# A change to a kernel

A Trainium2 kernel in raw Bass. Each change is traced through the code before it is run; then its result is given, and at the end why.

## The inputs

From the reference program:

~~~python
D_MODEL = 1024
BATCH = 1
SEQ = 512
DEPTH = 2
BLOCK = 128
NORM_EPS = 1e-6
SWA_WINDOW = 128
SWA_HEADS = 4
SWA_KV_HEADS = 2
SWA_HEAD_DIM = 64
CONV_WIDTH = 256
CONV_K = 3
MLA_HEADS = 4
MLA_Q_RANK = 256
MLA_KV_RANK = 128
MLA_NOPE_DIM = 64
MLA_ROPE_DIM = 32
MLA_V_DIM = 64
ROPE_THETA = 10000.0
SB_HEADS = 4
SB_HEAD_DIM = 64
GROUP_WIDTH = 256
N_GROUPS = 4
D_MIX = GROUP_WIDTH * N_GROUPS
A_Q = SWA_HEADS * SWA_HEAD_DIM
A_KV = SWA_KV_HEADS * SWA_HEAD_DIM
SB_W = SB_HEADS * SB_HEAD_DIM
IN_SIZES = (A_Q, A_KV, A_KV,
            CONV_WIDTH, CONV_WIDTH, CONV_WIDTH,
            MLA_Q_RANK, MLA_KV_RANK, MLA_ROPE_DIM,
            SB_W, SB_W, SB_W,
            D_MIX)
D_IN = int(sum(IN_SIZES))
SPLIT_IDX = [int(v) for v in np.cumsum(IN_SIZES)[:-1]]
GRID_W = 64
CTX_LEN = 256
HEAD_DIM = 64
ATTN_W = D_MODEL // 2
N_Q_HEADS = ATTN_W // HEAD_DIM
N_KV_HEADS = max(1, N_Q_HEADS // 4)
GQA_GROUP = N_Q_HEADS // N_KV_HEADS
KV_W = N_KV_HEADS * HEAD_DIM
Q0 = 0
def setup_inputs(seed=0):
    out = dict(first_inputs(seed))
    for name, value in second_inputs(seed + 1).items():
        if name != "x":
            out[name + "_2"] = value
    return out
def setup_inputs(seed=0):
    import zlib
    import numpy as np
    out = dict(_drawn_inputs(seed))
    spreads = {}
    factors = {'attn_sinks': 5.289,
     'conv_b': 8.0,
     'mla_q_norm': 5.051,
     'mla_kv_norm': 3.468,
     'ctx_2': 3.787,
     'g_pre_mix_2': 4.657,
     'g_post_mix_2': 4.634,
     'g_pre_ffn_2': 3.259,
     'g_post_ffn_2': 4.749,
     'g_q_2': 8.0,
     'g_k_2': 8.0,
     'b_hy_conv_2': 8.0,
     'hy_b1_2': 8.0,
     'hy_fr1_2': 8.0,
     'hy_b2_2': 7.226,
     'hy_fr2_2': 8.0,
     'b_ffn_conv_2': 8.0}
    for name, (base, spread) in spreads.items():
        noise = np.random.default_rng([zlib.crc32(name.encode()), seed]).standard_normal(out[name].shape)
        drawn = base * np.exp(spread * noise) if base else spread * noise
        out[name] = jnp.asarray(drawn.astype(out[name].dtype))
    for name, factor in factors.items():
        out[name] = (out[name] * factor).astype(out[name].dtype)
    return out
~~~

## The kernel

This version passes the check below. Parts that the changes do not touch are left out, as marked.

~~~python
from contextlib import ExitStack
import concourse.bass as bass
from concourse import mybir
from concourse.alu_op_type import AluOpType as ALU
F32 = mybir.dt.float32
I32 = mybir.dt.int32
F32R = mybir.dt.float32r
ACT = mybir.ActivationFunctionType
AX_X = mybir.AxisListType.X
P = 128
D = 1024
SBUF0 = 1152
# ... lines 13 to 16 left out
T = 512
# ... lines 18 to 29 left out
C_ONES, C_ID, C_END = 0, 128, 804
# ... lines 31 to 33 left out
LC = 256
Q_H, KV_H, H_D = 8, 2, 64
FK = 22
# ... lines 37 to 58 left out
    vt_ready=8, vt_copied=8, sc_ready=32, negmax=32, p_exp=32, p_norm=32, pt_ready=32, pt_copied=32,
    o_ready=32, o_copied=32, z_ready=16, z_ln=16, sp_done=16, sp_masked=16, wz_ready=16, a_exp=16,
    a_masked=16, sbo_ready=4, sbo_copied=4, conv_done=2, y_squared=8, y_summed=4, y_normed=8,
    gate_sig=8, gate_mul_a=4, gate_mul_b=4, y_ready=8, z_squared=KD, z_added=KD - 2, z_summed=1, zn_ready=KD, x_updated_a=4, x_updated_b=4,
    link_act=48, link_dve=94,
)
START = dict(x_updated_a=4, x_updated_b=4, sum_read=1, acc0_free=1, acc1_free=1, rot_ready=1, acc_ready=1, mod_used=1, z_added=1,
             w_lo_a=R1, w_lo_b=R1)
def counts2(blocks, queries_ctx):
    tiles = Q_H * blocks
    return dict(
        w2_hi=W2N, w2_lo_a=W2N, w2_lo_b=W2N, xh2=16, yh2=8, yl2_a=4, yl2_b=4, gt2=FK, gh2=FK,
        loaded2=16, loaded_f=48, tables_f=32, tables_h=32, md_ready=1, x2_squared=16, x2_summed=2, sum2_read=9, rstd2=9,
        xs2=16, xl2=16, acc2=80, acc2_0_free=40, acc2_1_free=40, down_used=20,
        hn_squared=5, hn_summed=5, hn_normed=5, turn_ready=5, hn_turned=5, v2_ready=blocks, v2_copied=blocks,
        flt_in=2, flt_arg=2, flt_sin=2, flt_h=blocks, flt_decayed=blocks, flt_sums=1, flt_abs=1, flt_norm=1,
# ... lines 75 to 81 stand in the diff
START2 = dict(g_ready=2, z2_added=1)
SHARED = dict(
    w2_hi="w_hi", w2_lo_a="w_lo_a", w2_lo_b="w_lo_b", xh2="xh_ready", yh2="yh_ready", yl2_a="yl_a", yl2_b="yl_b",
    acc2="acc_ready", sc2="sc_ready", neg2="negmax", pe2="p_exp", pn2="p_norm", pt2="pt_ready", pc2="pt_copied",
    o2="o_ready", oc2="o_copied", x2_updated_a="x_updated_a", x2_updated_b="x_updated_b")
def base2(name):
    one = SHARED.get(name)
    return START2.get(name, 0) + (DEPTH * PER1[one] + START.get(one, 0) if one else 0)
def freed(j):
    if j < 14:
        return "acc2", j + 1
    if j < 22:
        return "acc2", 20 + (j - 14) + 1
    if j < 22 + 2 * FK:
        return "acc2", 28 + (j - 22) + 1
# ... lines 97 to 104 left out
def build(nc, x_in, ctx_in, pos, w1, mla_w, p1, consts, consts2, cond, wmod, modp, w2, p2, tables, tabs_c, rope2, out):
    with ExitStack() as ctx:
        def sb(name, col, n, dt=F32):
            return nc.alloc_sbuf_tensor_at(name, [P, n], dt, offset=SBUF0 + 4 * col)
        ps_t = ctx.enter_context(nc.psum_tensor("banks", [P, 8 * 512], F32))
        ps = [ps_t[:, i * 512:(i + 1) * 512] for i in range(8)]
# ... lines 111 to 114 left out
        PC, PX = counts2(LC // P, True), counts2(NT, False)
        for name in ("w2_hi", "w2_lo_a", "w2_lo_b"):
            PC[name] = W2N + 2
        sm2 = {n: sm[SHARED[n]] if n in SHARED else ctx.enter_context(nc.semaphore(n)) for n in PX}
# ... lines 119 to 154 left out
        st_t = sb("st_t", 56536, 160)
# ... lines 156 to 164 left out
        X = [x_t[:, c * 512:(c + 1) * 512] for c in range(KD)]
# ... lines 166 to 170 left out
        Y = [y_t[:, c * 512:(c + 1) * 512] for c in range(KD)]
        Z = Y
# ... lines 173 to 178 left out
        VM_IN = [Y[4 + h] for h in range(M_H)]
        ROT = Y[7][64:96, :]
# ... lines 181 to 183 left out
        ones, bd, ident = cst[:, C_ONES:C_ONES + P], cst[:, C_BD:C_BD + P], cst[:, C_ID:C_ID + P]
# ... lines 185 to 189 left out
        KCS, VCS = vd_t[:, 0:2 * LC], vd_t[:, 2 * LC:4 * LC]
        KALL, VALL = kh_t[:, 0:768], kh_t[:, 768:1536]
# ... lines 192 to 195 left out
        def p2c(c, rows=slice(0, P)):
            return par2[rows, c:c + 1]
        def view2(is_ctx):
# ... lines 199 to 202 left out
            return dict(
                L=n, B=b, X=cut(big, KD, 8192) if is_ctx else X, XH=cut(xh_t, KD), XL=cut(xl_t, KD), Y=cut(y_t, KD), PX=cut(big, 8),
# ... lines 205 to 215 left out
                SPEC=[m_t[:, 2048 + i * 512:2560 + i * 512] for i in range(b)],
                TC=[TABC[:, i * n:(i + 1) * n] for i in range(b)], TS=[TABS[:, i * n:(i + 1) * n] for i in range(b)],
                COS=cs_t[:, 0:n], SIN=cs_t[:, 512:512 + n], ROT=v3_t[:, 0:n], SQ=[prob_t[:, i * n:(i + 1) * n] for i in range(4)],
                K=KCS[:, 0:LC] if is_ctx else KALL, KNEW=KCS[:, 0:LC] if is_ctx else KALL[:, LC:LC + T],
                V=[VCS[:, i * P:(i + 1) * P] for i in range(b)] if is_ctx else [VALL[:, i * P:(i + 1) * P] for i in range(6)],
                V0=0 if is_ctx else LC // P, W=LC if is_ctx else LC + T,
                tiles=[(i, j, half) for i in range(b) for j in range(4) for half in range(2)],
                which=1 if is_ctx else 0, RSTD=[RSTD[i][:, 0:n] for i in range(2)],
                PR=[prob_t[:, 0:768], prob_t[:, 768:1536]], PT=[v3_t[:, 0:768], v3_t[:, 768:1536]], first=0 if is_ctx else W2N + 2,
            )
        def at2_of(is_ctx, l):
            def at2(name, i):
                i += base2(name)
                return sm2[name], i if is_ctx else l * PX[name] + PC[name] + i
# ... lines 230 to 239 left out
        def tile(i):
            kind, h, b = TILES[i]
            qs = slice(b * P, (b + 1) * P)
            if kind == "a":
                kv, r = h // 2, slice(64 * (h // 2), 64 * (h // 2) + 64)
                k0 = max(b - 1, 0)
                mask = cst[:, C_CAUS:C_CAUS + P] if b == 0 else cst[:, C_CAUS:C_CAUS + 2 * P]
                return dict(q=H[AQ + h % 2][r, qs], k=H[AK][r, k0 * P:(b + 1) * P], n=b + 1 - k0, k0=k0, kind=kind,
                            v=lambda j: va_t[:, j * P + 64 * kv:j * P + 64 * kv + 64], h=h, b=b, y=Y[h // 2],
                            base=64 * (h % 2))
            return dict(q=QH[h][0:M_K, qs], k=KH[h][0:M_K, 0:(b + 1) * P], n=b + 1, k0=0, kind=kind,
                        v=lambda j: vm_t[:, j * 256 + 64 * h:j * 256 + 64 * h + 64], h=h, b=b, y=Y[4 + h // 2],
# ... lines 252 to 254 left out
        M_SCALE = float(M_K) ** -0.5
# ... lines 256 to 260 left out
        def _(sp):
# ... lines 262 to 299 left out
            def loads2(is_ctx, l):
# ... lines 301 to 314 left out
                if not is_ctx:
                    sp.wait_ge(*at2("x2_updated_a", 0))
                    sp.wait_ge(*at2("x2_updated_b", 0))
# ... lines 318 to 345 left out
            sp.wait_ge(*after_ctx("x2_updated_a", 8 * (1 + DEPTH)))
            sp.wait_ge(*after_ctx("x2_updated_b", 8 * (1 + DEPTH)))
# ... lines 348 to 350 left out
        def _(pe):
# ... lines 352 to 354 left out
            with pe.Fori(0, DEPTH) as l:
# ... lines 356 to 360 left out
                def sums(which, sem, count, squares):
                    pe.wait_ge(*at("sum_read", which))
                    for c, (waits, s) in enumerate(squares):
# ... lines 364 to 419 left out
                def values(b, n_v):
                    bank = ps[3 + b % 2]
# ... lines 422 to 424 left out
                    for i, c in enumerate((AV, DV, DV + 1)):
                        mm = pe.transpose(bank[:, i * P:(i + 1) * P], H[c][:, b * P:(b + 1) * P], ident)
# ... lines 427 to 431 left out
                for b in range(NT):
                    bank = ps[3 + b % 2]
# ... lines 434 to 436 left out
                    for h in range(M_H):
                        mm = pe.transpose(bank[:, h * 64:(h + 1) * 64], VM_IN[h][64:128, b * P:(b + 1) * P], cst[64:128, C_ID + 64:C_ID + 128])
                    mm.then_inc(sm["vt_ready"], 1)
                def scores(i):
                    t = tile(i)
                    if i == 0:
                        pe.wait_ge(*at("vt_copied", 8))
                    if t["kind"] == "m":
                        pe.wait_ge(*at("rot_ready", 5))
                        pe.wait_ge(*at("kr_copied", 4))
                    if i >= 2:
                        pe.wait_ge(*at("p_exp", i - 1))
                    w = t["n"] * P
                    bank = ps[3 + i % 2]
                    pe.matmul(bank[:, 0:w], t["q"], t["k"], start=True, stop=False)
                    if t["kind"] == "a" and t["n"] == 2:
                        pe.matmul(bank[:, 0:P], ident, cst[:, C_PREV:C_PREV + P], start=False, stop=False)
                    pe.matmul(bank[:, w - P:w], ident, cst[:, C_CAUS:C_CAUS + P], start=False, stop=True).then_inc(sm["sc_ready"], 1)
                def probs_t(i):
                    t = tile(i)
                    pe.wait_ge(*at("p_norm", i + 1))
                    if i >= 1:
                        pe.wait_ge(*at("pt_copied", i))
                    for j in range(t["n"]):
                        mm = pe.transpose(ps[5][:, j * P:(j + 1) * P], pr_t[:, (i % 2) * 512 + j * P:(i % 2) * 512 + (j + 1) * P], ident)
                    mm.then_inc(sm["pt_ready"], 1)
                def values_p(i):
                    t = tile(i)
                    pe.wait_ge(*at("pt_copied", i + 1))
                    if i >= 2:
                        pe.wait_ge(*at("o_copied", i - 1))
                    c = (i % 4) * P
                    for j in range(t["n"]):
                        mm = pe.matmul(ps[6][t["base"]:t["base"] + 64, c:c + P], t["v"](t["k0"] + j),
                                       pt_t[:, (i % 2) * 512 + j * P:(i % 2) * 512 + (j + 1) * P],
                                       start=j == 0, stop=j == t["n"] - 1)
                    mm.then_inc(sm["o_ready"], 1)
                rest = list(range(16, NH))
                for s in range(TN + 3):
                    if s < TN:
                        scores(s)
                    if 0 <= s - 2 < TN:
                        probs_t(s - 2)
                    if 0 <= s - 3 < TN:
                        values_p(s - 3)
# ... lines 482 to 484 left out
                    elif s in (3, 5, 7, 9):
# ... lines 486 to 489 left out
                def z_scores(u, bank, stop):
                    h, k = U[u]
                    r = slice(64 * (h % 2), 64 * (h % 2) + 64)
                    w = T - k * P
                    return pe.matmul(bank[:, 0:w], H[DK + h // 2][r, k * P:(k + 1) * P], H[DQ + h // 2][r, k * P:T],
# ... lines 495 to 535 left out
            def run2(is_ctx, l):
                at2, landed2, slot2 = at2_of(is_ctx, l)
                v = view2(is_ctx)
                n, B, Y2, PX2, TC, TS = v["L"], v["B"], v["Y"], v["PX"], v["TC"], v["TS"]
                tiles = v["tiles"]
# ... lines 541 to 543 left out
                def sum_begin(which):
                    pe.wait_ge(*at2("sum2_read", which))
# ... lines 546 to 568 left out
                def head_sum(i):
                    pe.wait_ge(*at2("hn_squared", i + 1))
                    sum_begin(1 + i)
                    pe.matmul(ps[2][:, 0:n], bd, v["SQ"][i % 4], start=True, stop=True).then_inc(sm2["hn_summed"], 1)
                def head_turn(i):
# ... lines 574 to 578 left out
                    src = v["KNEW"] if i == 0 else PX2[1 + i]
                    pe.matmul(ps[3][:, 0:n], cst[:, C_SW2:C_SW2 + P], src, start=True, stop=True).then_inc(sm2["turn_ready"], 1)
                sum_begin(0)
# ... lines 582 to 610 left out
                def spectrum(f):
# ... lines 612 to 615 left out
                    bank = ps[6 + f % 2]
                    for b in range(B):
                        pe.matmul(bank[:, 0:256], TC[b][:, f * P:(f + 1) * P], v["HP"][b], start=b == 0, stop=b == B - 1)
                    for b in range(B):
                        mm = pe.matmul(bank[:, 256:512], TS[b][:, f * P:(f + 1) * P], v["HM"][b], start=b == 0, stop=b == B - 1)
                    mm.then_inc(sm2["spec_ready"], 1)
                def values2():
                    for b in range(B):
                        pe.wait_ge(*at2("v2_copied", b - 1)) if b >= 2 else pe.wait_ge(*at2("flt_decayed", B))
                        pe.wait_ge(*at2("acc2_0_free", 1))
                        pe.sem_inc(waits_passed, 1)
                        pe.transpose(ps[4 + b % 2][:, 0:P], PX2[0][:, b * P:(b + 1) * P], ident).then_inc(sm2["v2_ready"], 1)
                def fourier_in():
                    pe.wait_ge(*at2("acc2_0_free", 4))
                    pe.wait_ge(*at2("acc2_1_free", 4))
                    for b in range(B):
                        bank = ps[6 + b % 2]
                        pe.wait_ge(*at2("four_copied", b - 1)) if b >= 2 else pe.wait_ge(*at2("spec_copied", B))
                        for i in range(2):
                            mm = pe.matmul(bank[:, i * 256:(i + 1) * 256], PX2[6 + i][:, b * P:(b + 1) * P], cst[:, C_FD:C_FD + 256],
# ... lines 636 to 645 left out
                    for step in between.get(j, []):
                        step()
                pe.wait_ge(*at2("tables_h", 32))
                pe.wait_ge(*at2("four_copied", B))
                for i in range(2):
                    dst = acc(14 + i)
                    for b in range(B):
                        pe.matmul(dst, v["FG"][b][:, i * 256:i * 256 + P], TC[b], start=b == 0, stop=False)
                        mm = pe.matmul(dst, v["FG"][b][:, i * 256 + P:(i + 1) * 256], TS[b], start=False, stop=b == B - 1)
                    mm.then_inc(sm2["acc2"], 1)
                pe.wait_ge(*at2("acc2_0_free", 8))
                pe.wait_ge(*at2("acc2_1_free", 8))
                for i in range(2):
                    dst = acc(16 + i)
                    for k in range(2):
# ... lines 661 to 711 stand in the diff
                    pe.wait_ge(*at2("ut_copied", b - 1)) if b >= 2 else pe.wait_ge(*at2("pe2", len(tiles)))
                    for i in range(2):
                        mm = pe.transpose(bank[:, i * P:(i + 1) * P], v["UC"][2 + i][:, b * P:(b + 1) * P], ident)
                    mm.then_inc(sm2["ut_ready"], 1)
                pe.wait_ge(tables_u[0 if is_ctx else 1], 32 if is_ctx else l * 32 + 32)
                pe.wait_ge(*at2("ut_copied", B))
                for f in range(B):
                    bank = ps[5 + f % 2]
                    if f >= 2:
                        pe.wait_ge(*at2("us_mul", f - 1))
                    for b in range(B):
                        pe.matmul(bank[:, 0:256], TC[b][:, f * P:(f + 1) * P], v["UT"][b], start=b == 0, stop=b == B - 1)
# ... lines 724 to 730 stand in the diff
                        pe.wait_ge(*at2("us_done", f + 1))
                        pe.matmul(dst, v["YR"][f][:, i * P:(i + 1) * P], TC[f], start=f == 0, stop=False)
                        mm = pe.matmul(dst, v["YI"][f][:, i * P:(i + 1) * P], TS[f], start=False, stop=f == B - 1)
                    mm.then_inc(sm2["acc2"], 1)
                def z_sum(which):
                    sum_begin((6, 8)[which])
                    pe.wait_ge(*at2("z2_added", (KD - 2) * (which + 1)))
                    pe.matmul(ps[2][:, 0:n], ones, v["ZSQ"][which][0], start=True, stop=False)
                    pe.wait_ge(*at2("z2_squared", KD * (which + 1)))
                    pe.matmul(ps[2][:, 0:n], ones, v["ZSQ"][which][KD - 1], start=False, stop=True).then_inc(sm2["z2_summed"], 1)
                for c in range(KD):
                    product3(20 + c, 14 + c, ("yh2", "yl2_a", "yl2_b", 0) if c == 0 else None)
                z_sum(0)
                sum_begin(7)
                for c in range(KD):
# ... lines 746 to 803 left out
            for j in range(2):
# ... lines 805 to 807 left out
                for k in range(KD):
                    pe.wait_ge(sk["kv_xl"], k + 1)
                    o = slice(k * P, (k + 1) * P)
# ... lines 811 to 817 left out
            for b in range(2):
                mm = pe.transpose(ps[3][:, b * P:(b + 1) * P], v["PX"][0][:, b * P:(b + 1) * P], ident)
# ... lines 820 to 823 left out
        def _(act):
# ... lines 825 to 830 left out
            with act.Fori(0, DEPTH) as l:
# ... lines 832 to 835 left out
                def rstd(which, sem, i, width, dst):
                    act.wait_ge(*at(sem, i))
                    nc.scalar.activation(dst, ps[2], ACT.Ln, bias=eps, scale=1.0 / width).then_inc(sm["sum_read"], 1)
                    act.wait_ge(*at("sum_read", which + 1))
                    nc.scalar.activation(dst, dst, ACT.Exp, scale=-0.5).then_inc(sm["rstd_ready"], 1)
                def w_high(j):
                    act.wait_ge(w_landed[j % R1], 16 * (l * (W1N // R1) + j // R1 + 1))
                    act.wait_ge(*at("acc_ready", product_of(j - 2) + 1 if j >= 2 else 0))
                    nc.scalar.activation(WH[j % 2], RING[j % R1], ACT.Copy).then_inc(sm["w_hi"], 1)
# ... lines 845 to 849 left out
                for c in range(KD):
                    act.wait_ge(*at("xs_ready", c + 1))
                    nc.scalar.activation(XH[c], H[c], ACT.Copy).then_inc(sm["xh_ready"], 1)
                w_high(1)
                def take(n, dst, scale=1.0, rows=slice(0, P), extra=None):
                    act.wait_ge(*at("acc_ready", n + 1))
                    nc.scalar.activation(dst, ps[n % 2][rows, :], ACT.Copy, scale=scale).then_inc(sm[f"acc{n % 2}_free"], 1)
# ... lines 857 to 871 left out
                for h in range(M_H):
                    act.wait_ge(*at("acc_ready", 17 + h))
                    nc.scalar.activation(QH[h][0:M_K, :], ps[h % 2][0:M_K, :], ACT.Copy).then_inc(sm["qc_in"], 1)
                    act.wait_ge(*at("qc_in", h + 1))
                    act.sem_inc(sm[f"acc{h % 2}_free"], 1)
                for h in range(M_H):
                    act.wait_ge(*at("acc_ready", 21 + h))
                    nc.scalar.activation(KH[h][0:64, :], ps[h % 2][0:64, :], ACT.Copy)
                    nc.scalar.activation(VM_IN[h][64:128, :], ps[h % 2][64:128, :], ACT.Copy).then_inc(sm["kvc_in"], 1)
# ... lines 881 to 883 left out
                for s in range(TN + 3):
                    if s < TN:
# ... lines 886 to 890 left out
                        nc.scalar.activation(pr_t[:, (s % 2) * 512:(s % 2) * 512 + w], ps[3 + s % 2][:, 0:w], ACT.Exp,
                                             bias=st_t[:, 32 + s:33 + s], scale=1.0 if t["kind"] == "a" else M_SCALE,
                                             accum_out=st_t[:, 64 + s:65 + s]).then_inc(sm["p_exp"], 1)
                        if t["kind"] == "a":
                            link(nc.scalar.activation(st_t[:, 128 + s:129 + s], pcol(P_SINK + t["h"]), ACT.Exp,
                                                      bias=st_t[:, 32 + s:33 + s]))
                    if 0 <= s - 2 < TN:
# ... lines 898 to 902 left out
                        nc.scalar.activation(pt_t[:, (i % 2) * 512:(i % 2) * 512 + w], ps[5][:, 0:w], ACT.Copy).then_inc(sm["pt_copied"], 1)
                    if s in (4, 5, 6, 7):
                        act.wait_ge(*at("rot_ready", 1))
                        nc.scalar.activation(KH[s - 4][64:96, :], KR[64:96, :], ACT.Copy).then_inc(sm["kr_copied"], 1)
# ... lines 907 to 912 left out
                def group_square(g):
# ... lines 914 to 916 left out
                    for i in range(2):
                        nc.scalar.activation(SQ[2 + i], Y[2 * g + i], ACT.Square).then_inc(sm["y_squared"], 1)
# ... lines 919 to 924 left out
                for u in range(len(U) + 1):
                    if u < len(U):
# ... lines 927 to 932 left out
                        link(nc.scalar.activation(lz, lz, ACT.Exp, scale=-1.0))
                        nc.scalar.activation(lz, lz, ACT.Ln, bias=one).then_inc(sm["z_ln"], 1)
                    if u >= 1:
# ... lines 936 to 940 left out
                        nc.scalar.activation(a_t[:, OFF[k]:OFF[k] + w], ps[5][:, 0:w], ACT.Exp).then_inc(sm["a_exp"], 1)
# ... lines 942 to 952 left out
                for c in range(KD):
                    act.wait_ge(*at("y_ready", c + 1))
                    nc.scalar.activation(XH[c], Y[c], ACT.Copy).then_inc(sm["yh_ready"], 1)
# ... lines 956 to 964 left out
            def run2(is_ctx, l):
                at2, landed2, slot2 = at2_of(is_ctx, l)
                v = view2(is_ctx)
                n, B, tiles, per = v["L"], v["B"], v["tiles"], PC if is_ctx else PX
                def rstd(which, sem, i, width, dst):
                    act.wait_ge(*at2(sem, i))
                    nc.scalar.activation(dst, ps[2][:, 0:n], ACT.Ln, bias=eps, scale=1.0 / width).then_inc(sm2["sum2_read"], 1)
                    act.wait_ge(*at2("sum2_read", which + 1))
                    nc.scalar.activation(dst, dst, ACT.Exp, scale=-0.5).then_inc(sm2["rstd2"], 1)
                def take(i, dst):
                    act.wait_ge(*at2("acc2", i + 1))
                    nc.scalar.activation(dst, ps[i % 2][:, 0:n], ACT.Copy).then_inc(sm2[f"acc2_{i % 2}_free"], 1)
                def pre_norm(which, r, shift):
                    for c in range(KD):
                        if which or not is_ctx:
                            act.wait_ge(*at2("x2_updated_b" if c % 2 else "x2_updated_a", 4 * which - 4 + c // 2 + 1))
# ... lines 981 to 984 left out
                    for c in range(KD):
                        act.wait_ge(*at2("xs2", 8 * which + c + 1))
                        nc.scalar.activation(v["XH"][c], v["H"][c], ACT.Identity, bias=md[:, shift + c:shift + c + 1]).then_inc(sm2["xh2"], 1)
                def w_high(j):
# ... lines 989 to 995 left out
                    nc.scalar.activation(WH[j % 2], slot2(j), ACT.Copy).then_inc(sm2["w2_hi"], 1)
# ... lines 997 to 1007 left out
                def head_rstd(i):
                    if i >= 2:
                        act.wait_ge(*at2("hn_normed", i - 1))
                    elif i == 0:
# ... lines 1012 to 1019 left out
                def spec_copy(f):
                    act.wait_ge(*at2("spec_ready", f + 1))
                    nc.scalar.activation(v["SPEC"][f], ps[6 + f % 2][:], ACT.Copy).then_inc(sm2["spec_copied"], 1)
                def conv_mid(i, c, dst):
                    act.wait_ge(*at2("acc2", i + 1))
                    nc.scalar.activation(dst, ps[i % 2][:, 0:n], ACT.Identity, bias=p2c(P_HCB + c), scale=p2c(P_HCW + 6 + c)).then_inc(sm2["conv_mid"], 1)
                between = {0: [lambda: filter_sin(0)], 1: [lambda: filter_sin(1), lambda: nc.scalar.preload_act_table_set(LNEXP), lambda: head_square(0)],
                           2: [lambda: head_square(1), filter_abs, lambda: head_rstd(0)], 3: [lambda: head_square(2)],
                           4: [lambda: spec_copy(0), lambda: head_square(3), lambda: head_rstd(1)],
                           5: [lambda: spec_copy(1), lambda: head_square(4), lambda: head_rstd(2)],
                           6: ([lambda: spec_copy(2)] if B > 2 else []) + [lambda: head_rstd(3)],
                           7: ([lambda: spec_copy(3)] if B > 2 else []) + [lambda: head_rstd(4)]}
                for j in range(14):
                    if j in (0, 2, 4, 6):
                        take(j, v["PX"][j])
                    if j >= 8:
                        conv_mid(j, j - 8, v["UC"][j - 8])
                    w_high(j + 2)
                    for step in between.get(j, []):
                        step()
# ... lines 1040 to 1060 stand in the diff
                        act.wait_ge(*at2("hy_out", c - 5))
                    nc.scalar.activation(v["XH"][c], v["Y"][c], ACT.Copy).then_inc(sm2["yh2"], 1)
                def z_square(which, i):
                    act.wait_ge(*at2("acc2", i + 1))
                    nc.scalar.activation(v["ZSQ"][which][i - (20, 72)[which]], ps[i % 2][:, 0:n], ACT.Square).then_inc(sm2["z2_squared"], 1)
                for c in range(KD):
                    z_square(0, 20 + c)
                    w_high(14 + c + 2)
                rstd(6, "z2_summed", 1, D, v["RSTD"][0])
                pre_norm(1, 7, SH2)
                nc.scalar.preload_act_table_set("sigmoid_and_others")
                with act.Fori(0, FK // 2) as g:
                    for q in range(4):
                        i = 28 + q
                        dst = (v["AG"] if q % 2 == 0 else v["AV"])[q // 2]
                        c = g * 2 + q // 2 + FK * (q % 2)
# ... lines 1077 to 1080 left out
                        nc.scalar.activation(dst, ps[i % 2][:, 0:n], ACT.Identity, bias=par2[:, bass.ds(P_FCB + c, 1)],
                                             scale=par2[:, bass.ds(P_FCW + 2 * FK + c, 1)]).then_inc(sm2["conv_mid"], 1)
                        sem, val = landed2(24 + q)
                        act.wait_ge(sem, g * 16 + val)
                        nc.scalar.activation(WH[q % 2], slot2(24 + q), ACT.Copy).then_inc(sm2["w2_hi"], 1)
                        if q % 2 == 1:
# ... lines 1087 to 1091 left out
                            nc.scalar.activation(gh_t[:, bass.ds((g * 2 + q // 2) * n, n)], v["SG"][q // 2], ACT.Copy).then_inc(sm2["gh2"], 1)
# ... lines 1093 to 1097 left out
                rstd(8, "z2_summed", 2, D, v["RSTD"][0])
# ... lines 1099 to 1102 left out
            for j in range(2):
                act.wait_ge(w_landed[(W2N + j) % R2], 16 * (DEPTH * W1N // R1 + (W2N + j) // R2 + 1))
                nc.scalar.activation(WH[j], RING2[(W2N + j) % R2], ACT.Copy).then_inc(sm2["w2_hi"], 1)
            for c in range(KD):
                act.wait_ge(*after_ctx("x2_updated_b" if c % 2 else "x2_updated_a", 4 + c // 2 + 1))
                nc.scalar.activation(v["H"][c], v["X"][c], ACT.Square).then_inc(sk["kv_squared"], 1)
            act.wait_ge(sk["kv_summed"], 1)
            nc.scalar.activation(v["RSTD"][0], ps[2][:, 0:LC], ACT.Ln, bias=eps, scale=1.0 / D).then_inc(sk["kv_link"], 1)
            act.wait_ge(sk["kv_link"], 1)
            nc.scalar.activation(v["RSTD"][0], v["RSTD"][0], ACT.Exp, scale=-0.5).then_inc(sk["kv_rstd"], 1)
            for c in range(KD):
                act.wait_ge(sk["kv_xs"], c + 1)
                nc.scalar.activation(v["XH"][c], v["H"][c], ACT.Identity, bias=md[:, SH1 + c:SH1 + c + 1]).then_inc(sk["kv_xh"], 1)
            act.wait_ge(sk["kv_acc"], 1)
            nc.scalar.activation(v["PX"][0], ps[0][:, 0:LC], ACT.Copy).then_inc(sk["kv_taken"], 1)
# ... lines 1118 to 1120 left out
            nc.scalar.activation(v["RSTD"][1], ps[2][:, 0:LC], ACT.Ln, bias=eps, scale=1.0 / 64).then_inc(sk["kv_link"], 1)
            act.wait_ge(sk["kv_link"], 2)
            nc.scalar.activation(v["RSTD"][1], v["RSTD"][1], ACT.Exp, scale=-0.5).then_inc(sk["kv_krstd"], 1)
# ... lines 1124 to 1126 left out
        def _(dve):
# ... lines 1128 to 1149 left out
            with dve.Fori(0, DEPTH) as l:
# ... lines 1151 to 1161 left out
                def modulation(i):
                    dve.wait_ge(mod_landed[i % RM], 16 * (l * (MODN // RM) + i // RM + 1))
                    for half in range(2):
                        for w in range(2):
                            col = 96 * half + 2 * i + w
                            dve.wait_ge(*at("mod_used", 4 * i + 2 * half + w))
                            nc.vector.tensor_tensor_reduce(out=mod_scratch, in0=MRING[i % RM][:, half * 512:(half + 1) * 512],
                                                           in1=cbc[:, w * D + half * 512:w * D + (half + 1) * 512], scale=1.0, scalar=0.0,
                                                           op0=ALU.mult, op1=ALU.add, accum_out=mtmp[:, col:col + 1]).then_inc(sm["mod_used"], 1)
# ... lines 1171 to 1177 left out
                def take(n, dst, scale=None):
                    dve.wait_ge(*at("acc_ready", n + 1))
                    if scale is None:
                        ins = nc.vector.tensor_copy(dst, ps[n % 2])
                    else:
                        ins = nc.vector.tensor_scalar(dst, ps[n % 2], scale, None, ALU.mult)
# ... lines 1184 to 1213 left out
                def short_conv(step):
# ... lines 1215 to 1217 left out
                    u, y = H[BC + i], Y[2 + i]
# ... lines 1219 to 1221 left out
                    elif step % 5 == 1:
                        link(nc.vector.tensor_scalar(y, u, w[2], pcol(P_CB + i), ALU.mult, ALU.add))
                    elif step % 5 == 2:
                        link(nc.vector.scalar_tensor_tensor(y[:, 1:T], u[:, 0:T - 1], w[1], y[:, 1:T], ALU.mult, ALU.add))
                    elif step % 5 == 3:
# ... lines 1227 to 1230 left out
                for s in range(TN + 4):
                    if s < TN:
                        t = tile(s)
                        w = t["n"] * P
                        mx, neg = st_t[:, s:s + 1], st_t[:, 32 + s:33 + s]
                        dve.wait_ge(*at("sc_ready", s + 1))
                        link(nc.vector.tensor_reduce(mx, ps[3 + s % 2][:, 0:w], AX_X, ALU.max))
# ... lines 1238 to 1241 left out
                    if 0 <= s - 1 < TN:
# ... lines 1243 to 1245 left out
                        den = st_t[:, 64 + i:65 + i]
                        inv = st_t[:, 96 + i:97 + i]
                        dve.wait_ge(*at("p_exp", i + 1))
                        if t["kind"] == "a":
                            dve.wait_ge(sm["link_act"], l * PER1["link_act"] + i + 1)
                            link(nc.vector.tensor_tensor(den, den, st_t[:, 128 + i:129 + i], ALU.add))
                        link(nc.vector.reciprocal(inv, den))
                        pr = pr_t[:, (i % 2) * 512:(i % 2) * 512 + w]
                        nc.vector.tensor_scalar(pr, pr, inv, None, ALU.mult).then_inc(sm["p_norm"], 1)
# ... lines 1255 to 1277 left out
                def group_norm(g):
                    dve.wait_ge(*at("rstd_ready", 4 + g))
                    for c in (2 * g, 2 * g + 1):
                        nc.vector.scalar_tensor_tensor(Y[c], Y[c], pcol(P_GRP + c), RSTD[g % 2], ALU.mult, ALU.mult).then_inc(sm["y_normed"], 1)
                U = units()
                for u in range(len(U) + 1):
# ... lines 1284 to 1291 left out
                    if u >= 1 and U[u - 1][1] == 0:
# ... lines 1293 to 1295 left out
                        nc.vector.tensor_copy(Y[6 + h // 2][base:base + 64, :], ps[6][base:base + 64, :]).then_inc(sm["sbo_copied"], 1)
# ... lines 1297 to 1303 left out
                for c in range(KD):
                    if c == 0:
                        dve.wait_ge(*at("y_normed", 6))
                    elif c == 6:
# ... lines 1308 to 1310 left out
                    nc.vector.tensor_tensor(Y[c], Y[c], H[GATE + c], ALU.mult).then_inc(sm["y_ready"], 1)
                x_low("yh_ready", "yl_b", Y)
# ... lines 1313 to 1336 left out
            def run2(is_ctx, l):
                at2, landed2, slot2 = at2_of(is_ctx, l)
                v = view2(is_ctx)
                n, B, tiles, per = v["L"], v["B"], v["tiles"], PC if is_ctx else PX
# ... lines 1341 to 1365 left out
                def filter_arg(i):
                    h, kk = v["H12"], v["ROT"][0:64, :]
                    b1, fr = (P_B1, P_FR1) if i == 0 else (P_B2, P_FR2)
                    rows = slice(0, 64)
# ... lines 1370 to 1387 left out
                def filter_inv():
                    dve.wait_ge(*at2("flt_norm", 1))
                    link(nc.vector.tensor_scalar(ninv[:], ps[3][:, 0:2], float(n), None, ALU.mult))
                    nc.vector.reciprocal(ninv[:], ninv[:]).then_inc(sm2["flt_inv"], 1)
# ... lines 1392 to 1404 left out
                def values2():
                    for b in range(B):
                        dve.wait_ge(*at2("v2_ready", b + 1))
                        nc.vector.tensor_copy(v["V"][v["V0"] + b], ps[4 + b % 2][:, 0:P]).then_inc(sm2["v2_copied"], 1)
# ... lines 1409 to 1417 left out
                    dve.sem_inc(sm2[f"acc2_{i % 2}_free"], 1)
                between = {0: [lambda: filter_arg(0)], 1: [lambda: filter_arg(1)], 2: [filter_decay, lambda: head_norm(0)],
                           3: [filter_inv], 4: [lambda: head_turn(0), lambda: head_norm(1)],
                           5: [values2, lambda: head_norm(2)], 6: [lambda: head_turn(1), lambda: head_norm(3)],
                           7: [lambda: head_turn(2), lambda: head_norm(4)],
                           8: [lambda: head_turn(3)], 9: [lambda: head_turn(4)], 10: [four_copy]}
                for j in range(14):
                    if j in (1, 3, 5, 7):
                        take(j, v["PX"][j])
                    if j >= 8:
                        conv_sides(j, (P_HCW + j - 8, P_HCW + 12 + j - 8), j - 8, v["UC"][j - 8])
                    w_low(j + 2)
                    for step in between.get(j, []):
                        step()
                for i in range(2):
# ... lines 1433 to 1461 stand in the diff
                for b in range(B):
                    dve.wait_ge(*at2("ut_ready", b + 1))
                    nc.vector.tensor_copy(v["UT"][b], ps[3 + b % 2][:, 0:256]).then_inc(sm2["ut_copied"], 1)
                for f in range(B):
                    dve.wait_ge(*at2("us_ready", f + 1))
                    bank, sp = ps[5 + f % 2], v["SPEC"][f]
                    nc.vector.tensor_tensor(v["UM"][f], bank[:], sp, ALU.mult)
                    nc.vector.tensor_tensor(v["YR"][f], bank[:, 0:256], sp[:, 256:512], ALU.mult)
                    nc.vector.tensor_tensor(v["YI"][f], bank[:, 256:512], sp[:, 0:256], ALU.mult).then_inc(sm2["us_mul"], 1)
                for i in range(2):
                    y = v["Y"][6 + i]
                    dve.wait_ge(*at2("acc2", 19 + i))
                    link(nc.vector.tensor_scalar(y, v["UC"][2 + i], p2c(P_HB + i), None, ALU.mult))
                    nc.vector.scalar_tensor_tensor(y, ps[i][:, 0:n], ninv[:, i:i + 1], y, ALU.mult, ALU.add).then_inc(sm2[f"acc2_{i}_free"], 1)
                    dve.wait_ge(*at2(f"acc2_{i}_free", 10))
# ... lines 1477 to 1479 left out
                def z_take(which, c):
                    i = (20, 72)[which] + c
                    dve.wait_ge(*at2("z2_squared", 8 * which + c + 1))
                    nc.vector.tensor_copy(v["Z"][which][c], ps[i % 2][:, 0:n]).then_inc(sm2[f"acc2_{i % 2}_free"], 1)
                def z_norm(which, r, i_end, g):
# ... lines 1485 to 1488 left out
                    for c in range(KD):
                        nc.vector.scalar_tensor_tensor(z[c], z[c], md[:, g + c:g + c + 1], v["RSTD"][0], ALU.mult, ALU.mult).then_inc(sm2["zn2"], 1)
                        if c % 2:
                            dve.wait_ge(*at2("zn2", 8 * which + c + 1))
                            nc.vector.tensor_tensor(v["X"][c], v["X"][c], z[c], ALU.add).then_inc(sm2["x2_updated_b"], 1)
# ... lines 1494 to 1497 left out
                dve.wait_ge(*at2("x2_updated_a", 4))
                dve.wait_ge(*at2("x2_updated_b", 4))
# ... lines 1500 to 1561 left out
        def _(pool):
            for name in START2:
                pool.sem_inc(sm2[name], START2[name])
            with pool.Fori(0, DEPTH) as l:
# ... lines 1566 to 1598 left out
                x_low("yh_ready", "yl_a", Y)
# ... lines 1600 to 1609 left out
            def run2(is_ctx, l):
# ... lines 1611 to 1617 left out
                def y_low(c):
                    pool.wait_ge(*at2("yh2", c + 1))
                    pool.tensor_tensor(v["XL"][c], v["Y"][c], v["XH"][c].bitcast(F32), ALU.subtract).then_inc(sm2["yl2_a"], 1)
# ... lines 1621 to 1631 left out
                def residual(which):
                    for c in range(0, KD, 2):
                        pool.wait_ge(*at2("zn2", 8 * which + c + 1))
                        pool.tensor_tensor(v["X"][c], v["X"][c], v["Z"][which][c], ALU.add).then_inc(sm2["x2_updated_a"], 1)
                def z_add(which, c):
                    z = v["ZSQ"][which]
                    pool.wait_ge(*at2("z2_squared", KD * which + c + 1))
                    pool.wait_ge(*at2("z2_added", (KD - 2) * which + c - 1))
                    pool.tensor_tensor(z[0], z[0], z[c], ALU.add).then_inc(sm2["z2_added"], 1)
# ... lines 1641 to 1664 left out
def kernel(**inp):
# ... lines 1666 to 1714 left out
    pairs = np.concatenate([np.concatenate([head(0, j), head(0, 4 + j)]) for j in range(4)])
    order2 = np.concatenate([np.arange(640, 768), np.arange(512, 640), pairs, np.arange(768, 1792)])
    rows2 = np.concatenate([pairs, np.arange(512, 1024)])
# ... lines 1718 to 1735 left out
    def tables_of(n):
        t = np.arange(n, dtype=np.float64)
        lay = lambda m: m.reshape(n // P, P, -1).transpose(1, 0, 2).reshape(P, -1)
        wide = np.zeros((8, P, max(n * n // P, 512 * n // P)), f4)
        put = lambda i, m: wide[i].__setitem__((slice(0, m.shape[0]), slice(0, m.shape[1])), m)
# ... lines 1741 to 1744 left out
        for i, m in enumerate((np.cos(a1), np.sin(a1), np.cos(a2) * s2, -np.sin(a2) * s2, np.cos(a3), np.sin(a3))):
# ... lines 1746 to 1756 left out
        return wide
# ... lines 1758 to 1782 left out
~~~

## The check

Each version is built for the chip and then run in the instruction-level simulator with its race detector on. The run must end, and the outputs must be finite and agree with the reference within bounds. A version can fail by a data race, a semaphore race, a deadlock, NaN or inf, wrong values, a read of memory that it has not written, or a refusal by the build. The simulator fills memory that was never written with NaN and refuses most reads of bytes that still belong to an earlier tile.

## Change 1, to the kernel above

~~~diff
--- before.py
+++ after.py
@@ -75,7 +75,7 @@
         flt_inv=1, spec_ready=blocks, spec_copied=blocks, four_ready=blocks, four_copied=blocks,
         conv_mid=50, conv2=50, u_ready=2, ut_ready=blocks, ut_copied=blocks, us_ready=blocks, us_mul=blocks,
         us_done=blocks, hy_out=2, sc2=tiles, neg2=tiles, pe2=tiles, pn2=tiles, pt2=tiles, pc2=tiles,
-        pd2=0 if queries_ctx else tiles, o2=tiles, oc2=tiles, z2_squared=16, z2_added=12, z2_summed=2, zn2=16, x2_updated_a=8, x2_updated_b=8,
+        pd2=0 if queries_ctx else tiles, o2=tiles // 2, oc2=tiles // 2, z2_squared=16, z2_added=12, z2_summed=2, zn2=16, x2_updated_a=8, x2_updated_b=8,
         gate_sig2=FK, gate_mul2=FK, g_ready=FK, link2_dve=LINK_DVE2[queries_ctx],
     )
 LINK_DVE2 = {True: 61, False: 93}
@@ -661,51 +661,58 @@
                         mm = pe.matmul(dst, par2[:, NP2 + k * 256 + i * P:NP2 + k * 256 + (i + 1) * P], PX2[6 + k], start=k == 0, stop=k == 1)
                     mm.then_inc(sm2["acc2"], 1)
                 KB = v["W"] // P
-                def scores(i):
-                    b, j, half = tiles[i]
-                    r = slice(64 * half, 64 * half + 64)
-                    if i == 0:
+                pairs = len(tiles) // 2
+                HALF = [slice(0, 64), slice(64, 128)]
+                def scores(p):
+                    b, j, _ = tiles[2 * p]
+                    if p == 0:
                         pe.wait_ge(*at2("hn_turned", 5))
                         pe.wait_ge(*at2("v2_copied", B))
                         pe.wait_ge(*at2("md_ready", 1))
-                    if i >= 2:
-                        pe.wait_ge(*at2("pe2", i - 1))
-                    if i == 1:
                         pe.wait_ge(*at2("four_copied", B))
-                    o = 1536 + 1024 * (i % 2)
+                    else:
+                        pe.wait_ge(*at2("pe2", 2 * p))
                     for c0 in range(0, v["W"], 512):
                         c1 = min(c0 + 512, v["W"])
-                        mm = pe.matmul(ps_t[:, o + c0:o + c1], PX2[2 + j][r, b * P:(b + 1) * P], v["K"][r, c0:c1], start=True, stop=True)
-                    mm.then_inc(sm2["sc2"], 1)
+                        for half, r in enumerate(HALF):
+                            o = 1536 + 1024 * half
+                            mm = pe.matmul(ps_t[:, o + c0:o + c1], PX2[2 + j][r, b * P:(b + 1) * P], v["K"][r, c0:c1], start=True, stop=True)
+                            if c1 == v["W"]:
+                                mm.then_inc(sm2["sc2"], 1)
                 def probs_t(i):
+                    half = i % 2
                     pe.wait_ge(*at2("pn2", i + 1))
-                    if i >= 1:
-                        pe.wait_ge(*at2("pc2", i))
+                    if i >= 2:
+                        pe.wait_ge(*at2("pc2", i - 1))
                         if KB > 4:
-                            pe.wait_ge(*at2("pd2", i))
+                            pe.wait_ge(*at2("pd2", i - 1))
+                    elif i == 0:
+                        sum_begin(6)
                     else:
-                        sum_begin(6)
+                        pe.wait_ge(*at2("acc2_1_free", 9))
+                    wide = ps[(7, 1)[half]]
                     for k in range(KB):
-                        bank = ps[7][:, k * P:(k + 1) * P] if k < 4 else ps[2][:, (k - 4) * P:(k - 3) * P]
-                        mm = pe.transpose(bank, v["PR"][i % 2][:, k * P:(k + 1) * P], ident)
+                        bank = wide[:, k * P:(k + 1) * P] if k < 4 else ps[2][:, 256 * half + (k - 4) * P:256 * half + (k - 3) * P]
+                        mm = pe.transpose(bank, v["PR"][half][:, k * P:(k + 1) * P], ident)
                     mm.then_inc(sm2["pt2"], 1)
-                def values_p(i):
-                    b, j, half = tiles[i]
-                    pe.wait_ge(*at2("pc2", i + 1))
+                def values_p(p):
+                    pe.wait_ge(*at2("pc2", 2 * p + 2))
                     if KB > 4:
-                        pe.wait_ge(*at2("pd2", i + 1))
-                    pe.wait_ge(*at2("oc2", i - 1)) if i >= 2 else pe.wait_ge(*at2("acc2_0_free", 9))
-                    r = slice(64 * half, 64 * half + 64)
+                        pe.wait_ge(*at2("pd2", 2 * p + 2))
+                    pe.wait_ge(*at2("oc2", p - 1)) if p >= 2 else pe.wait_ge(*at2("acc2_0_free", 9))
+                    c = (p % 2) * P
                     for k in range(KB):
-                        mm = pe.matmul(ps[0][r, 0:P], v["V"][k][:, r], v["PT"][i % 2][:, k * P:(k + 1) * P], start=k == 0, stop=k == KB - 1)
+                        for half, r in enumerate(HALF):
+                            mm = pe.matmul(ps[0][r, c:c + P], v["V"][k][:, r], v["PT"][half][:, k * P:(k + 1) * P], start=k == 0, stop=k == KB - 1)
                     mm.then_inc(sm2["o2"], 1)
-                for i in range(len(tiles) + 3):
-                    if i < len(tiles):
-                        scores(i)
-                    if 0 <= i - 2 < len(tiles):
-                        probs_t(i - 2)
-                    if 0 <= i - 3 < len(tiles):
-                        values_p(i - 3)
+                for p in range(pairs + 2):
+                    if p < pairs:
+                        scores(p)
+                    if 0 <= p - 1 < pairs:
+                        probs_t(2 * p - 2)
+                        probs_t(2 * p - 1)
+                    if 0 <= p - 2 < pairs:
+                        values_p(p - 2)
                 pe.wait_ge(*at2("u_ready", 2))
                 for b in range(B):
                     bank = ps[3 + b % 2]
@@ -724,7 +731,7 @@
                     for b in range(B):
                         mm = pe.matmul(bank[:, 256:512], TS[b][:, f * P:(f + 1) * P], v["UT"][b], start=b == 0, stop=b == B - 1)
                     mm.then_inc(sm2["us_ready"], 1)
-                pe.wait_ge(*at2("oc2", len(tiles)))
+                pe.wait_ge(*at2("oc2", len(tiles) // 2))
                 for i in range(2):
                     dst = acc(18 + i)
                     for f in range(B):
@@ -1040,21 +1047,24 @@
                 act.wait_ge(*at2("four_copied", B))
                 take(14, v["PX"][6])
                 take(16, v["Y"][4])
-                for i in range(len(tiles) + 2):
-                    if i < len(tiles):
-                        act.wait_ge(*at2("neg2", i + 1))
-                        if i >= 2:
-                            act.wait_ge(*at2("pt2", i - 1))
-                        nc.scalar.activation(v["PR"][i % 2][:, 0:v["W"]], ps_t[:, 1536 + 1024 * (i % 2):1536 + 1024 * (i % 2) + v["W"]], ACT.Exp,
-                                             bias=st_t[:, 32 + i:33 + i], scale=0.125, accum_out=st_t[:, 64 + i:65 + i]).then_inc(sm2["pe2"], 1)
-                    if i >= 2:
-                        t = i - 2
-                        act.wait_ge(*at2("pt2", t + 1))
-                        if t >= 2:
-                            act.wait_ge(*at2("o2", t - 1))
-                        w = min(512, v["W"])
-                        nc.scalar.activation(v["PT"][t % 2][:, 0:w], ps[7][:, 0:w], ACT.Copy).then_inc(sm2["pc2"], 1)
-                act.wait_ge(*at2("oc2", len(tiles)))
+                for p in range(len(tiles) // 2 + 1):
+                    if p < len(tiles) // 2:
+                        for i in (2 * p, 2 * p + 1):
+                            half = i % 2
+                            act.wait_ge(*at2("neg2", i + 1))
+                            if i >= 2:
+                                act.wait_ge(*at2("pt2", i - 1))
+                            nc.scalar.activation(v["PR"][half][:, 0:v["W"]], ps_t[:, 1536 + 1024 * half:1536 + 1024 * half + v["W"]], ACT.Exp,
+                                                 bias=st_t[:, 32 + i:33 + i], scale=0.125, accum_out=st_t[:, 64 + i:65 + i]).then_inc(sm2["pe2"], 1)
+                    if p >= 1:
+                        for t in (2 * p - 2, 2 * p - 1):
+                            half = t % 2
+                            act.wait_ge(*at2("pt2", t + 1))
+                            if p >= 2:
+                                act.wait_ge(*at2("o2", p - 1))
+                            w = min(512, v["W"])
+                            nc.scalar.activation(v["PT"][half][:, 0:w], ps[(7, 1)[half]][:, 0:w], ACT.Copy).then_inc(sm2["pc2"], 1)
+                act.wait_ge(*at2("oc2", len(tiles) // 2))
                 act.wait_ge(*at2("acc2_1_free", 9))
                 for c in range(KD):
                     if c >= 6:
@@ -1433,29 +1443,39 @@
                     nc.vector.tensor_tensor(v["UC"][2 + i], v["UC"][2 + i], v["UC"][4 + i], ALU.mult).then_inc(sm2["u_ready"], 1)
                 take(15, v["PX"][7])
                 take(17, v["Y"][5])
-                for i in range(len(tiles) + 4):
-                    if i < len(tiles):
-                        dve.wait_ge(*at2("sc2", i + 1))
-                        o = 1536 + 1024 * (i % 2)
-                        link(nc.vector.tensor_reduce(st_t[:, i:i + 1], ps_t[:, o:o + v["W"]], AX_X, ALU.max))
-                        nc.vector.tensor_scalar(st_t[:, 32 + i:33 + i], st_t[:, i:i + 1], -0.125, None, ALU.mult).then_inc(sm2["neg2"], 1)
-                    if 0 <= i - 1 < len(tiles):
-                        t = i - 1
-                        dve.wait_ge(*at2("pe2", t + 1))
-                        link(nc.vector.reciprocal(st_t[:, 96 + t:97 + t], st_t[:, 64 + t:65 + t]))
-                        pr = v["PR"][t % 2][:, 0:v["W"]]
-                        nc.vector.tensor_scalar(pr, pr, st_t[:, 96 + t:97 + t], None, ALU.mult).then_inc(sm2["pn2"], 1)
-                    if 0 <= i - 2 < len(tiles) and v["W"] > 512:
-                        t = i - 2
-                        dve.wait_ge(*at2("pt2", t + 1))
-                        if t >= 2:
-                            dve.wait_ge(*at2("o2", t - 1))
-                        nc.vector.tensor_copy(v["PT"][t % 2][:, 512:v["W"]], ps[2][:, 0:v["W"] - 512]).then_inc(sm2["pd2"], 1)
-                    if 0 <= i - 3 < len(tiles):
-                        b, j, half = tiles[i - 3]
-                        r = slice(64 * half, 64 * half + 64)
-                        dve.wait_ge(*at2("o2", i - 2))
-                        nc.vector.tensor_copy(v["Y"][j][r, b * P:(b + 1) * P], ps[0][r, 0:P]).then_inc(sm2["oc2"], 1)
+                pairs = len(tiles) // 2
+                def row_max(i):
+                    dve.wait_ge(*at2("sc2", i + 1))
+                    o = 1536 + 1024 * (i % 2)
+                    link(nc.vector.tensor_reduce(st_t[:, i:i + 1], ps_t[:, o:o + v["W"]], AX_X, ALU.max))
+                    nc.vector.tensor_scalar(st_t[:, 32 + i:33 + i], st_t[:, i:i + 1], -0.125, None, ALU.mult).then_inc(sm2["neg2"], 1)
+                def probs(i):
+                    dve.wait_ge(*at2("pe2", i + 1))
+                    link(nc.vector.reciprocal(st_t[:, 96 + i:97 + i], st_t[:, 64 + i:65 + i]))
+                    pr = v["PR"][i % 2][:, 0:v["W"]]
+                    nc.vector.tensor_scalar(pr, pr, st_t[:, 96 + i:97 + i], None, ALU.mult).then_inc(sm2["pn2"], 1)
+                def turned_tail(i):
+                    half, p = i % 2, i // 2
+                    dve.wait_ge(*at2("pt2", i + 1))
+                    if p >= 1:
+                        dve.wait_ge(*at2("o2", p))
+                    nc.vector.tensor_copy(v["PT"][half][:, 512:v["W"]], ps[2][:, 256 * half:256 * half + v["W"] - 512]).then_inc(sm2["pd2"], 1)
+                def outs(p):
+                    b, j, _ = tiles[2 * p]
+                    dve.wait_ge(*at2("o2", p + 1))
+                    nc.vector.tensor_copy(v["Y"][j][:, b * P:(b + 1) * P], ps[0][:, (p % 2) * P:(p % 2 + 1) * P]).then_inc(sm2["oc2"], 1)
+                for p in range(pairs + 2):
+                    if p < pairs:
+                        row_max(2 * p)
+                        row_max(2 * p + 1)
+                        probs(2 * p)
+                    if 0 <= p - 1 < pairs and v["W"] > 512:
+                        turned_tail(2 * p - 2)
+                        turned_tail(2 * p - 1)
+                    if p < pairs:
+                        probs(2 * p + 1)
+                    if 0 <= p - 2 < pairs:
+                        outs(p - 2)
                 def y_low(c):
                     dve.wait_ge(*at2("yh2", c + 1))
                     nc.vector.tensor_tensor(v["XL"][c], v["Y"][c], v["XH"][c].bitcast(F32), ALU.subtract).then_inc(sm2["yl2_b"], 1)
~~~

### Trace

1. Hunks in order.
 - Counts: `o2` and `oc2` go from `tiles` to `tiles // 2`.
 - PE: `scores(p)` issues both heads of a pair into banks 3-4 and 5-6. `probs_t` uses bank 7 or 1, with tails in bank 2 at column 0 or 256. `values_p(p)` writes both partition halves of bank 0 at column 0 or 128. There is a new loop of `pairs + 2` trips.
 - PE: the wait before `acc(18)` becomes `oc2` at half the count.
 - ACT: exp and `PT` copies go by pairs; the bank is `ps[(7, 1)[half]]`.
 - DVE: `row_max`, `probs`, `turned_tail` and `outs` replace the old loop. `outs` copies 128 partitions.

2. Sizes. Main stream: B=4, 32 tiles, 16 pairs, W=768, KB=6. Context: B=2, 16 tiles, 8 pairs, W=256, KB=2, no tails. `tiles` has `half` innermost, so tiles 2p and 2p+1 share b and j.
 `o2` rises once per `values_p`: 16 or 8. `outs` raises `oc2` equally. `Q_H * blocks // 2` gives 16 and 8, so the bases of the next layer agree. `sc2` rises once per half where `c1 == v["W"]`, 32 in all. `pt2`, `pc2`, `pd2`, `pe2` and `pn2` stay per tile. Any waiter on `oc2` in omitted lines is not visible.

3. Can the first trips hang?
 - PE p=0: scores(0), sc2=2. DVE: row_max 0,1, neg2=2. ACT: exp 0,1, pe2=2. DVE: probs 0,1, pn2=2.
 - PE p=1: scores(1) needs pe2≥2; probs_t(0), probs_t(1) give pt2=2. ACT p=1: exp(2) needs pt2≥1, exp(3) needs pt2≥2, then copies 0,1, pc2=2. DVE p=1: row_max 2,3; probs(2) on pe2≥3; tails 0,1 on pt2≥1,2; probs(3).
 - PE p=2: scores(2) on pe2≥4; probs_t(2) on pn2≥3, pc2≥1, pd2≥1; probs_t(3) on 4, 2, 2; values_p(0) on pc2≥2, pd2≥2, giving o2=1.
 - DVE p=2: tail(2) needs pt2≥3 and o2≥1, both issued without needing that tail. ACT p=2: exp(4) on pt2≥3, exp(5) on pt2≥4, then copy(2) on o2≥1.
 Each demand points backward.

4. Middle and last trips. PE p=4: values_p(2) needs oc2≥1, from outs(0) in DVE trip 2. PE p=16: probs_t(30) needs pn2≥31, pc2≥29, pd2≥29, supplied by DVE trips 15 and 15 and ACT trip 15 with their successors: copy(28) is in ACT p=15, tail(28) in DVE p=15. values_p(14) needs pc2≥30, pd2≥30, oc2≥13. DVE p=16: tails 30,31 need pt2≥32 and o2≥15, given by values_p(14). PE p=17: values_p(15) needs pc2≥32, pd2≥32, oc2≥14, given by outs(13) in trip 15. The loop ends with oc2=16. No cycle appears. In the context pass the same walk lacks the tails and the `pd2` waits.

5. Are SBUF bytes overwritten early? exp(i) rewrites `PR[half]` after pt2≥i-1, meaning tile i-2 is transposed. The copy for pair p-1 rewrites `PT` after o2≥p-1, i.e. values_p(p-2). The tail waits `at2("o2", p)`, i.e. pair p-1 is consumed. Statistics columns remain one per tile, at most 127 of 160. DVE `link` calls remain two per tile, so `LINK_DVE2` stays right.

6. Is bank 1 free at probs_t(1)? Products 1,3,...,17 make nine frees, and `acc2_1_free` 9 includes `take(17, ...)`. Later odd tiles wait `pc2` i-1, which includes tile i-2's copy from bank 1. Product 19 comes after values_p's pc2≥32. Bank 0 waits `acc2_0_free` 9, including take(16), and acc(18) waits all of `oc2`. Banks 5 and 6 at p=0 wait `four_copied`; banks 3 and 4 wait `hn_turned` and `v2_copied`. Later scores wait pe2≥2p, after both row maxima by way of `neg2`.

7. Do interleaved groups in bank 0 clear each other? `start=k == 0` is used for both halves in the same bank. The Trainium skill's page on PSUM puts the cleared region at bank × written quadrants; halves 0-63 and 64-127 share no quadrant, so each sum survives. One `o2` increment on the half-1 matmul covers half 0, as matmuls finish in program order. The new 128-row copy reads both after that.

8. Bank 2, two engines. probs_t(4) writes columns 0:256 after pd2≥3, that is after tail(2). tail(3) reads columns 256:512 next on DVE. Does anything order tail(3) before probs_t(4)? pn2≥5 is probs(4), earlier than tail(2) on DVE; pe2≥6 is exp(5); pc2≥3 is ACT. None covers tail(3). The bytes are disjoint, but the bank and quadrants are one. The old wait was pd2≥i, which covered the whole bank. By the PSUM page such simultaneous access is a collision on the chip. This stays open as a hazard.

9. Bank 0 likewise: values_p(1) writes columns 128:256 after pc2≥4 and pd2≥4; outs(0) reads 0:128 after tail(3) and probs(5). The last known DVE point before values_p(1) is probs(5), through probs_t(5)'s pn2≥6, so outs(0) is not ordered against it. Bytes are disjoint again: same columns return only at p+2, closed by `oc2` p-1.

10. How much weight do these carry? First-layer `values_p` writes `ps[6]` at `c = (i % 4) * P`, and for the copies out of that bank it waits only on `o_copied` i-1. That rotates columns of one bank with a copy of tile i-1 possibly outstanding; `TILES` is not printed, so whether adjacent tiles share partitions is unsettled. The column rotation hints that disjoint columns are tolerated in the check, but does not prove it. In time, tail(3) is short and probs_t(4) first does four transposes in bank 7, so an actual overlap is narrow.

11. Operands: the transpose and the matmul output start at partitions 0 or 64; each matmul stays in one bank (512 then 256 columns). `outs` has one PSUM input and an SBUF output. All are legal.

12. Weighing. Counts, byte-level ordering, accumulation and progress all hold. The riskiest access is bank 2, shared by PE writes and DVE tails, where `pd2` i-1 closes reused bytes but not the whole bank; bank 0 is second. If the detector judges by bank regardless of columns, a PSUM conflict would be reported. With byte-level judging the version should pass, the somewhat likelier outcome.

Verdict before the run: it passes the check (chance of passing: 60 in 100).

### Result

The version failed with a data race.

~~~text
PsumBankConflict: PSUM bank conflict (core 0): PE WRITE(banks) and the earlier DVE READ(banks) both use PSUM bank 0, partitions 0-31, and nothing orders them: the earlier instruction is DVE instruction #1606 and engine PE is only synchronized with DVE instructions through #1605.
Prior Instruction I-14079 : DVE TensorCopy wait:S[o_ready]>=65 out=[dt.float32@y_t_54_set:[[4096, 128], [1, 128]]] in=[dt.float32@banks_set:[[4096, 128], [1, 128]]]  update:S[o_copied]++1
Current Instruction I-4855 :  PE Matmult wait:S[acc2_0_free]>=9 out=[dt.float32@banks_set+128:[[4096, 64], [1, 128]]] in=[dt.float32@v3_t_68_set:[[1536, 128], [1, 128]], dt.float32@vd_t_67_set+512:[[1024, 128], [1, 64]]] start_tensor_calc=True stop_tensor_calc=False tile_size=(128, 64) tile_position=(0, 0) 
  F
~~~

## Trying a fix

Step 9 found it: DVE #1606 is `outs(0)` in the first context pass (`o_ready` 65 is `o2` 1), and the PE Matmult at `banks_set+128` is `values_p(1)`. `oc2` must reach p. Step 8's bank 2 slip, including odd transposes beside even tails, needs whole-pair waits.

~~~diff
--- before.py
+++ after.py
@@ -686,5 +686,5 @@
                         pe.wait_ge(*at2("pc2", i - 1))
                         if KB > 4:
-                            pe.wait_ge(*at2("pd2", i - 1))
+                            pe.wait_ge(*at2("pd2", i - i % 2))
                     elif i == 0:
                         sum_begin(6)
@@ -700,5 +700,5 @@
                     if KB > 4:
                         pe.wait_ge(*at2("pd2", 2 * p + 2))
-                    pe.wait_ge(*at2("oc2", p - 1)) if p >= 2 else pe.wait_ge(*at2("acc2_0_free", 9))
+                    pe.wait_ge(*at2("oc2", p)) if p >= 1 else pe.wait_ge(*at2("acc2_0_free", 9))
                     c = (p % 2) * P
                     for k in range(KB):
@@ -1457,5 +1457,5 @@
                 def turned_tail(i):
                     half, p = i % 2, i // 2
-                    dve.wait_ge(*at2("pt2", i + 1))
+                    dve.wait_ge(*at2("pt2", 2 * p + 2))
                     if p >= 1:
                         dve.wait_ge(*at2("o2", p))
~~~

Each `values_p(p)` now follows `outs(p - 1)`. Both tails follow both transposes of their pair, and the next pair's transposes follow both tails. `outs(p - 1)` needs only PE trip p + 1, while `values_p(p)` is in trip p + 2; the tails need nothing later than their own PE trip. No cycle or count change results. The remaining risk is an unseen waiter on the halved `oc2` or `o2`, or another shared bank. Chance of passing: 86 in 100.

The patched version passed the check.

The run confirms that the patched version passes; it was not run on a chip. The patch cures the fault and keeps the pairing, but gives up the overlap of `outs(p - 1)` with `values_p(p)`, so the column rotation in bank 0 gains nothing. The bank 2 hunks were not tested alone. The try counts odd transposes beside even tails in step 8's slip, but step 8 names only `tail(3)` against `probs_t(4)`. The new `pt2` wait adds an order only for the first pair, `p = 0`: a later `turned_tail(2p)` already waits for `o2` at p, and `values_p(p - 1)`, which raises it, is issued after both transposes of pair p.

## Why change 1 failed

The rule is bank × quadrant, whatever the columns, as the Trainium skill's PSUM page has it. Before the change adjacent tiles had `r` in opposite halves, hence other quadrants, and `oc2` i-1 covered tile i-2 in the same half. Writing both halves per pair removed that protection. A chip is exposed too: an overlap raises `PSUM_COLLISION` and can give wrong data. Whether the timing overlaps there was not run.

The trace in hindsight. Step 9 found the very pair and its last edge, and step 8 had already cited the bank × quadrant rule. Steps 10 and 12 went wrong: step 10 took first-layer columns `c = (i % 4) * P` as a hint that disjoint columns are tolerated, though it said itself that the partition halves there were unsettled, and step 12 then held judging by bytes to be the likelier. Step 10 also counted a narrow overlap in time in the version's favour, but the check faults a missing order, however short the overlap. The removed lines held the contrary evidence: `r = slice(64 * half, 64 * half + 64)` alternates with each tile, so the old lag of one tile crossed quadrants. No step asked what had protected bank 0 before.

Step 8's pair in bank 2 is a second real hazard of the main pass; the patched version closes it with `at2("pd2", i - i % 2)`. The trace missed a third, in the first pair of the main pass: `turned_tail(0)` waits only for `pt2`≥1, while `probs_t(1)` may still write bank 2 from column 256. The patched version waits `at2("pt2", 2 * p + 2)`. The message reports neither.

To carry over. When a change pairs tiles that used to sit in opposite partition halves of one PSUM bank, recheck every lagging wait by bank × quadrant; splitting the columns does not replace the lost separation.
